# A change to a kernel

A Trainium2 kernel in raw Bass. Each change is traced through the code before it is run; then its result is given, and at the end why.

## The inputs

From the reference program:

~~~python
D_MODEL = 1024
BATCH = 1
SEQ = 256
DEPTH = 2
N_A_LAYERS = DEPTH // 2
N_B_LAYERS = DEPTH - N_A_LAYERS
CONV_WIDTH = 31
FOX_HEADS = 16
FOX_HEAD_DIM = D_MODEL // FOX_HEADS
MEM_LEN = 256
MEM_HEADS = 4
MEM_HEAD_DIM = D_MODEL // MEM_HEADS
D_FF = 4 * D_MODEL
Q_BLOCK = 128
RMS_EPS = 1e-6
LN_EPS = 1e-5
DEPTH_2 = 1
GLA_HEADS = 4
GLA_DK = D_MODEL // 16
GLA_DV = D_MODEL // 8
GLA_LOWRANK = 16
GLA_TAU = 16.0
GLA_CHUNK = 64
MOBA_HEADS = 4
MOBA_DH = 128
MOBA_BLOCK = 256
MOBA_TOPK = 3
MOBA_QCHUNK = 32
NUM_BUCKETS = 32
MAX_DISTANCE = 128
MAX_EXACT = NUM_BUCKETS // 2
D_FF_2 = 2816
FFN_RES = 0.5
EPS = 1e-6
N_MOD = 9
GLA_QK_W = GLA_HEADS * GLA_DK
GLA_V_W = GLA_HEADS * GLA_DV
MOBA_W = MOBA_HEADS * MOBA_DH
IN_SIZES = (GLA_QK_W, GLA_QK_W, GLA_V_W, GLA_LOWRANK, GLA_V_W, MOBA_W, MOBA_W, MOBA_W, D_MODEL, D_MODEL)
IN_WIDTH = sum(IN_SIZES)
_drawn_inputs = setup_inputs
def setup_inputs(seed=0):
    out = dict(first_inputs(seed))
    for name, value in second_inputs(seed + 1).items():
        if name != "x":
            out[name + "_2"] = value
    return out
def setup_inputs(seed=0):
    import zlib
    import numpy as np
    out = dict(_drawn_inputs(seed))
    spreads = {}
    factors = {'norm_mix_g': 2.958,
     'norm_mem_g': 8.0,
     'norm_memsrc_g': 8.0,
     'conv_pw1_b': 7.222,
     'conv_dw_b': 3.766,
     'conv_ln_g': 2.925,
     'conv_ln_b': 8.0,
     'kv_norm_g': 5.936,
     'b_ada_2': 6.522,
     'norm_ff1_2': 7.2,
     'norm_mix_2': 4.668,
     'b_gla_lr_2': 8.0,
     'gla_norm_2': 8.0,
     'rel_bias_2': 4.323,
     'norm_ff2_2': 7.532}
    for name, (base, spread) in spreads.items():
        noise = np.random.default_rng([zlib.crc32(name.encode()), seed]).standard_normal(out[name].shape)
        drawn = base * np.exp(spread * noise) if base else spread * noise
        out[name] = __import__('jax').numpy.asarray(drawn.astype(out[name].dtype))
    for name, factor in factors.items():
        out[name] = (out[name] * factor).astype(out[name].dtype)
    return out
~~~

## The kernel

This version passes the check below. Parts that the changes do not touch are left out, as marked.

~~~python
from contextlib import ExitStack
import numpy as np
import concourse.bass as bass
from concourse import mybir
F32 = mybir.dt.float32
F32R = mybir.dt.float32r
BF16 = mybir.dt.bfloat16
ACT = mybir.ActivationFunctionType
ALU = mybir.AluOpType
AX = mybir.AxisListType
P = 128
D = 1024
T = 256
KT = D // P
PAIRS = KT // 2
TT = T // P
FF = 4096
KF = FF // P
# ... lines 19 to 30 left out
NL = len(LEVELS)
SEGMENT = KT
# ... lines 33 to 38 stand in the diff
COLUMNS = [
    ("mix0", KT), ("mix1", KT), ("memq0", KT), ("memq1", KT), ("src0", KT), ("src1", KT),
# ... lines 41 to 87 left out
OPEN = ["foxo"]
TILEWISE = [name for name in RESIDUALS if name not in OPEN]
LAST = PAIRS - 1
# ... lines 91 to 115 left out
FOLDED = ["fox", "ffa", "mixn", "ffb", "final2"]
# ... lines 117 to 154 left out
def program(nc, dram, out):
    ctx = ExitStack()
    with ctx:
        cursor = [-(-nc.sbuf_base // 32) * 32]
        def place(name, shape, dt=F32, at=None):
            size = int(np.prod(shape[1:])) * (2 if dt == BF16 else 4)
            if at is None:
                at = cursor[0]
                cursor[0] += -(-size // 32) * 32
            return nc.alloc_sbuf_tensor_at(name, shape, dt, offset=at)
        raw = place("raw", [P, RING, KT * 256])
        wsplit = place("wsplit", [P, RING, 2, KT * 256], F32R)
# ... lines 167 to 173 stand in the diff
        rstd = place("rstd", [P, T])
        var = place("var", [P, T])
        cols = place("cols", [P, NCOL])
        mod = place("mod", [P, N_MOD * KT])
        cact = place("cact", [P, D])
        ones = place("ones", [P, P])
# ... lines 180 to 194 stand in the diff
        mk0 = phased("mk0", [P, KT, T], 24)
        mv0 = phased("mv0", [P, TT, D], 32)
# ... lines 197 to 203 left out
        spill = phased("spill", [P, 2, 2 * T], 59)
# ... lines 205 to 211 stand in the diff
        fk = phased("fk", [P, KT, T], 48)
        fv = phased("fv", [P, TT, D], 56)
        fo = phased("fo", [P, 2, KT, T], 40, F32R)
# ... lines 215 to 220 stand in the diff
        mq1 = phased("mq1", [P, KT, T], 40)
        inT = phased("inT", [P, 16, T], 0)
        inV = phased("inV", [P, TT, D], 16)
# ... lines 224 to 234 left out
        lmask = phased("lmask", [P, NL + 1, P], 58.5)
# ... lines 236 to 243 stand in the diff
        def pb(name, shape):
# ... lines 245 to 252 left out
        def S(name):
            if name not in sems:
                sems[name] = ctx.enter_context(nc.semaphore(name))
            return sems[name]
# ... lines 257 to 265 left out
        def groups(eng, n_chunks, body, unroll=RING, lead=0, tail=0, begun=0):
            first = lead
            last = max(first, (n_chunks - tail) // unroll * unroll)
            if last - first < 2 * unroll:
                first = last = begun
# ... lines 271 to 288 left out
        def _(sp):
# ... lines 290 to 305 left out
            sp.dma_start(mem_h[1][:], dram["memT"]).then_inc(S("mem_loaded"), 16)
# ... lines 307 to 333 left out
        def _(pe):
# ... lines 335 to 337 left out
            def acc_free(st, a, known_a):
# ... lines 339 to 341 left out
                    pe.wait_ge(S("memory_kept"), a + (st.base - KT - 1))
# ... lines 343 to 349 stand in the diff
                return nc.tensor.matmul(dst[:, 0:T], lo_w, h[:, 0, :], start=False, stop=stop,
# ... lines 351 to 370 left out
            def split_values():
                st = STAGE["memv1"]
                for c in range(st.chunks):
                    weights_ready(st, c)
                    pe.wait_ge(S("memory_kept"), 3 * (KT // 2) + c - 1)
                    for kt in range(KT):
                        if c == 0:
                            pe.wait_ge(S("mem_lo"), kt // 2 + 1)
# ... lines 379 to 385 stand in the diff
                        if c == 0 and kt == KT // 2 - 1:
# ... lines 387 to 433 left out
            def linear(name, h, ready, after=None, steps=False, parts=False, begun=()):
# ... lines 435 to 502 left out
                def part(c, p):
# ... lines 504 to 542 left out
            def norm_sums(name, pairs=range(PAIRS), filler=0):
                q = norm_index(name)
                first = LAST - 1 if name in FOLDED else 0
# ... lines 546 to 602 left out
            def attention(name, q, k, v, prob, probT, extra, dh, ready, leads=(), between={}, values_ready={}):
# ... lines 604 to 626 left out
                def queries(kt):
                    first = P * kt if causal else 0
                    return first, T * kt - first
                def turn(h):
# ... lines 631 to 634 left out
                    for kt in range(TT):
                        first, at = queries(kt)
# ... lines 637 to 640 left out
                def values(h):
# ... lines 642 to 650 left out
                    for dt in range(max(1, dh // P)):
                        for kt in range(TT):
                            first, at = queries(kt)
# ... lines 654 to 769 left out
            def fox_values(s):
# ... lines 771 to 774 left out
                for kt in range(TT):
                    first, at = P * kt, P * kt
# ... lines 777 to 912 left out
            attention("moba", inT[:, 8:12, :], inT[:, 12:16, :],
# ... lines 914 to 916 left out
                      between={0: lambda: gate_chunk(5, 5), 1: lambda: gate_chunk(6, 6),
                               2: lambda: gate_chunk(7, 7, span=([4, 5, 6, 7], True, False)),
# ... lines 919 to 926 stand in the diff
            linear("gu2", hA, pair_ready(norm_base("ffb")))
            residual("dn2", hid, {c: [(S("gu2_lo"), c + 1)] for c in range(KF2)}, "final2")
        @block.scalar
        def _(act):
            def wait(sem, value):
                act.wait_ge(S(sem), value)
            def split_hi(st, c, known):
# ... lines 934 to 938 left out
                nc.scalar.activation(wsplit[:, slot, 0, 0:elems_of(n)], raw[:, slot, 0:elems_of(n)],
                                     ACT.Copy).then_inc(S("w_hi"), 1)
            def low(st, a, known_a, width=T):
# ... lines 942 to 979 left out
            def memory_out(name, dest, after=None):
                st = STAGE[name]
                for c in range(st.chunks):
                    n = st.base + c
                    wait("native_done" if st.native else "chunk_done", n + 1)
                    nc.scalar.activation(dest(c), acc[:, n % 2, :, 0:T], ACT.Copy).then_inc(S("memory_kept"), 1)
# ... lines 986 to 991 left out
            def norm_root(name):
# ... lines 993 to 995 left out
                if name == "ffa":
                    inverse_root("norm_root", 2 * q, stat[:, 1, :], rstd[:], 1 / D, col("eps_sq"))
                else:
                    inverse_root("norm_root", 2 * q, stat[:, 0, :], root_of(name), 1 / D, col("rms_eps"))
            def norm_hi(name, dest, which=0, shift=None, pairs=range(PAIRS)):
                nb = norm_base(name) + PAIRS * which
                for p in pairs:
# ... lines 1003 to 1009 stand in the diff
                        if single and j == 0:
                            wait("first_h", SINGLE.index(name) + 1)
# ... lines 1012 to 1018 stand in the diff
                    last.then_inc(S("norm_hi"), 1)
# ... lines 1020 to 1022 left out
            def norm(name, src, ready, dests, shift=None):
# ... lines 1024 to 1026 left out
                for i, dest in enumerate(dests):
                    norm_hi(name, dest, i, shift)
            def residual(name, norm_name, dests, shift=None):
# ... lines 1030 to 1033 left out
                def last_tiles():
                    q = norm_index(norm_name)
                    for j in range(2 if deferred else 0):
                        kt = 2 * LAST + j
                        if j == 0:
# ... lines 1039 to 1045 stand in the diff
                        if j == 0:
                            wait("x_tile", TILEWISE.index(name) + 1)
                        else:
                            for sem, value in ready(LAST):
# ... lines 1050 to 1052 left out
                        elif j == 0:
                            wait("norm_stat", stat_count(q) + LAST - 1)
                        nc.scalar.activation(aux[:, square_at(norm_name, LAST), j, :], x[:, kt, :],
# ... lines 1056 to 1078 left out
                if norm_name == "ffa":
                    wait("norm_var", norm_index("ffa") + 1)
                    inverse_root("out1_root", 0, stat[:, 0, :], aux[:, 0, 1, :], 1 / D, col("rms_eps"))
                for i, dest in enumerate(dests):
                    norm_hi(norm_name, dest, i, shift)
            def hidden_hi(name, dest):
                def post(c, known):
# ... lines 1086 to 1095 stand in the diff
                hi = hidden_hi(up, hid)
                n = STAGE[up].chunks
                linear(up, post=lambda c, known: hi(c - 1, known - 1) if known >= 1 else None,
                       flush=lambda: hi(n - 1, n - 1))
            def gated_feed_forward(gu):
                hi = hidden_hi(gu, hid)
                n = STAGE[gu].chunks
                def post(c, known):
                    if known >= 1:
                        hi(c - 1, known - 1)
# ... lines 1106 to 1110 left out
            def attention(name, scale, prob, probT, dest, leads=(), between={}):
                _, n_heads, n_groups = next(a for a in ATTENTIONS if a[0] == name)
                b, gb = head_base(name)
                per_group = n_heads // n_groups
                tiles = 2 if name.startswith("mem") else 1
                def exps(h):
                    wait("att_max", 2 * (b + h + 1))
                    if h >= 2:
                        wait("att_turn", b + h - 1)
                    for qt in range(TT):
                        at = 2 * h + qt
                        last = nc.scalar.activation(prob[:, h % 2, qt, :], score[:, h % 2, qt, :], ACT.Exp,
                                                    bias=small[:, 1, at:at + 1], scale=scale,
                                                    accum_out=small[:, 2, at:at + 1])
                    last.then_inc(S("att_exp"), 1)
                def out_hi(g):
                    wait("att_out", b + per_group * (g + 1))
                    nc.scalar.activation(dest(g * tiles, tiles), stat[:, 0:tiles, :], ACT.Copy).then_inc(S("att_hi"), 1)
                leads = list(leads) + [None] * 3
                for i in range(3):
                    if leads[i]:
                        leads[i]()
                    if i < 2:
                        exps(i)
                for h in range(n_heads):
                    wait("att_turn", b + h + 1)
                    if h >= 2:
                        wait("att_out", b + h - 1)
                    src, dst = turned[:], probT[:, h % 2, :, :]
                    if name in ("fox", "moba"):
                        used = T + P
                        src = src.rearrange("p a t -> p (a t)")[:, 0:used]
                        dst = dst.rearrange("p a t -> p (a t)")[:, 0:used]
                    nc.scalar.activation(dst, src, ACT.Copy).then_inc(S("att_turned"), 1)
                    if h + 2 < n_heads:
                        exps(h + 2)
                    if h in between:
                        between[h]()
                    if (h + 1) % per_group == 0:
# ... lines 1150 to 1156 stand in the diff
                nc.scalar.activation(za_, z, ACT.Abs).then_inc(S(sem + "_ln"), 1)
                wait(sem + "_ln", 1)
# ... lines 1159 to 1165 left out
            def memory_gain(layer, kts):
                for kt in kts:
                    if layer == 0:
                        wait("mem_scaled", kt // 2 + 1)
                    else:
                        wait("mem_h", kt + 1)
                    nc.scalar.activation(mem_h[layer][:, kt, :], mem_h[1][:, kt, :], ACT.Copy,
                                         scale=col(f"src{layer}", kt)).then_inc(S("mem_h"), 1)
# ... lines 1174 to 1192 left out
            nc.scalar.activation(ident_bf[:], ident[:], ACT.Copy).then_inc(S("ident_bf"), 1)
            def copy_biases(c):
                row = rel_rows[:, c, :]
                wait("rel_made", c + 1)
                nc.scalar.activation(row, turned[:].rearrange("p a t -> p (a t)"),
                                     ACT.Copy, scale=float(P) ** 0.5).then_inc(S("rel_copied"), 1)
# ... lines 1199 to 1223 left out
            def ln_root():
                wait("log_table", LN_TABLE)
                wait("ln_stat", 2)
# ... lines 1227 to 1233 stand in the diff
                    wait("ln_lo", p - 1)
                for j in range(2):
# ... lines 1236 to 1238 left out
                    last = nc.scalar.activation(tsum[:, p % 2, j, :], conv[:, kt, :], ACT.Identity,
# ... lines 1240 to 1248 left out
            beside = {
# ... lines 1250 to 1253 left out
                (1, 0): lambda: (ln_silu(0), ln_silu(1), ln_hi(0)),
                (1, 1): lambda: (pw2_hi(0), ln_silu(2), ln_hi(1)),
                (1, 2): lambda: (pw2_hi(1), ln_silu(3)),
                (1, 3): lambda: (ln_hi(2), ln_hi(3), pw2_hi(2), pw2_hi(3)),
            }
            memory_out("memk0", lambda c: mk0[:, 2 * c:2 * c + 2, :], copy_biases)
# ... lines 1260 to 1266 stand in the diff
            for i in range(2):
                act.wait_ge(spilled[i], 16 * KT // 2)
            residual("pw2", "memq0", [hA])
            memory_attention(0, prob0, probT0, hM)
            residual("memo0", "ff0", [hA])
            feed_forward("up0")
            residual("down0", "fox", [hA])
            norm_hi("fox", hB, 1, pairs=[0, 1])
# ... lines 1275 to 1302 left out
            def fox_turned(h):
# ... lines 1304 to 1306 left out
                nc.scalar.activation(probT1[:, h % 2, :, :].rearrange("p a t -> p (a t)")[:, 0:T + P],
                                     turned[:].rearrange("p a t -> p (a t)")[:, 0:T + P],
                                     ACT.Copy).then_inc(S("att_turned"), 1)
# ... lines 1310 to 1312 left out
            for s in range(FOX_PAIRS):
# ... lines 1314 to 1323 left out
                nc.scalar.activation(fo[:, 0, s, :], stat[:, 0, :], ACT.Copy).then_inc(S("att_hi"), 1)
# ... lines 1325 to 1335 left out
            nc.scalar.activation(gain_sq[:], gain_sq[:], ACT.Identity, bias=col("rms_eps")).then_inc(S("gain_sq"), 1)
# ... lines 1337 to 1362 left out
            def behind_mixing(stage):
                def post(c, known):
# ... lines 1365 to 1370 left out
                    elif stage == "ingates" and c == VALUES_AT:
# ... lines 1372 to 1374 left out
                        nc.scalar.activation(o_gla[:], score[:].rearrange("p a b t -> p (a b) t"),
                                             ACT.Copy).then_inc(S("gla_kept"), 1)
                        wait("gla_scores", NL + 2)
                        act.dma_start(toep[:], skewed).then_inc(S("toep_loaded"), 16)
                    elif stage == "ingates" and c == ROOT_AT:
                        wait("gla_var", 2)
                        inverse_root("gla_root", 0, tsum[:], aux[:])
                return post
            skewed = bass.AP(tensor=skew_dram.tensor, offset=P - 1,
# ... lines 1384 to 1387 left out
            for c in range(ROOT_AT):
# ... lines 1389 to 1397 stand in the diff
            hi = hidden_hi("branch", hM)
            def branch(c, known):
                wait("acc_summed", STAGE["ingates"].acc_base + c + 1)
                nc.scalar.activation(gates[:, c, :, :], gates[:, c, :, :], ACT.Sigmoid).then_inc(S("gate_ready"), 1)
                if known >= 1:
                    hi(c - 1, known - 1)
            st = STAGE["branch"]
            linear("branch", post=branch, flush=lambda: hi(KT - 1, KT - 1), late=True)
# ... lines 1406 to 1410 left out
        def _(dve):
# ... lines 1412 to 1415 left out
            def split_lo(st, c, known):
# ... lines 1417 to 1420 left out
                V.tensor_tensor(wsplit[:, slot, 1, 0:e], raw[:, slot, 0:e], wsplit[:, slot, 0, 0:e].bitcast(F32),
                                ALU.subtract).then_inc(S("w_lo"), 1)
# ... lines 1423 to 1433 left out
            def linear(name, dest=None, before=None, early=None, post=None, flush=None, width=T, straight=False,
                       steps=False, combine=None, urgent=None, split=True):
                st = STAGE[name]
                def body(c, known):
# ... lines 1438 to 1445 left out
                    elif last:
                        if known == 0 and name in DEFERRED:
                            wait("norm_lo", norm_base(DEFERRED[name]) + PAIRS)
# ... lines 1449 to 1469 left out
            def operand_h(norm_name, p, src, gain):
                if p >= 2:
                    wait("norm_lo", norm_base(norm_name) + p - 1)
                for j in range(2):
                    kt = 2 * p + j
                    last = V.tensor_scalar(tsum[:, p % 2, j, :], src[:, kt, :], gain(kt), None, ALU.mult)
# ... lines 1476 to 1483 stand in the diff
                def add(a, ka, part, scalars, op):
                    par = (st.acc_base + ka) % 2
                    halves = open_acc(st, a) if name in OPEN else acc[:, par, :, part * T:(part + 1) * T]
                    if scalars is None:
                        pair = x[:, 2 * a:2 * a + 2, :]
                        return V.tensor_tensor(pair, pair, halves, ALU.add)
                    for j in range(2):
                        kt = 2 * a + j
                        last = V.scalar_tensor_tensor(out=x[:, kt, :], in0=halves[:, j, :], scalar=scalars(kt),
                                                      in1=x[:, kt, :], op0=op, op1=ALU.add)
                    return last
                def last_tile(a, ka, j, scalars):
# ... lines 1496 to 1509 left out
                    if operand:
# ... lines 1511 to 1515 left out
                        h, dest = tsum[:, a % 2, j, :], operand[1]
                        V.tensor_scalar(h, x[:, kt, :], operand[2](kt), None,
                                        ALU.mult).then_inc(S("norm_h" if j else "tile_h"), 1)
                        for low in range(2 * j):
                            if low == 0:
# ... lines 1521 to 1528 stand in the diff
                    if a != LAST or name not in TILEWISE:
                        wait("chunk_done", (a + 1) * st.per_acc + st.base)
                    if a == LAST and name in TILEWISE:
                        if operand:
                            wait("norm_lo", norm_base(operand[0]) + LAST - 1)
                        for j in range(1 if st.per_acc > 1 else 0, 2):
                            last_tile(a, ka, j, first)
                        return
                    if name in OPEN:
                        add(a, ka, 0, first, ALU.add if bias else ALU.mult).then_inc(S("acc_summed"), 1)
                    else:
                        add(a, ka, 0, first, ALU.add if bias else ALU.mult).then_inc(S("x_half"), 1)
# ... lines 1541 to 1546 left out
                def weigh(p):
                    wait("gain_sq", 2)
                    for q in range(0 if p == 1 else p, p + 1):
                        if q >= 1:
                            wait("weighted", q)
                        for j in range(2):
# ... lines 1553 to 1555 left out
                            else:
                                last = V.scalar_tensor_tensor(out=lowp[:, j, :], in0=squares, scalar=weight,
# ... lines 1558 to 1586 left out
            def norm_scale(name):
                q = norm_index(name)
                wait("norm_root", 2 * q + 1)
                if name == "ffa":
                    V.tensor_scalar(var[:], stat[:, 1, :], 1.0 / D, RMS_EPS * RMS_EPS, ALU.mult, ALU.add).then_inc(S("norm_var"), 1)
                else:
                    V.tensor_scalar(var[:], stat[:, 0, :], 1.0 / D, RMS_EPS, ALU.mult, ALU.add).then_inc(S("norm_var"), 1)
# ... lines 1594 to 1597 left out
            def norm_apply(name, src, dest, gain, which=0, shift=None, pairs=range(PAIRS)):
# ... lines 1599 to 1608 stand in the diff
                    if p == 0 and single:
                        wait("first_hi", SINGLE.index(name) + 1)
                        lo_tile(0).then_inc(S("first_lo"), 1)
                        wait("norm_hi", nb + 1)
                        lo_tile(1).then_inc(S("norm_lo"), 1)
# ... lines 1614 to 1621 stand in the diff
                    last.then_inc(S("norm_lo"), 1)
                for p in pairs:
                    if which or p >= 2:
                        wait("norm_lo", nb + p - 1)
                    for j in range(2):
                        kt = 2 * p + j
                        last = V.scalar_tensor_tensor(out=tsum[:, p % 2, j, :], in0=src[:, kt, :], scalar=gain(kt),
# ... lines 1629 to 1642 left out
            def norm_in_place(name, sem):
                norm_scale(name)
                for p in range(PAIRS):
                    for j in range(2):
                        kt = 2 * p + j
                        last = V.scalar_tensor_tensor(out=x[:, kt, :], in0=x[:, kt, :],
# ... lines 1649 to 1651 left out
            def lo_of(name, dest, pair):
                def lo(c, known):
# ... lines 1654 to 1664 stand in the diff
                st = STAGE[up]
                lo = lo_of(up, hid, True)
                def square(c, known):
                    par = (st.acc_base + known) % 2
                    t = tsum[:, par, :, :]
                    wait("acc_summed", c + (st.acc_base + 1))
                    V.scalar_tensor_tensor(out=t, in0=t, scalar=0.0, in1=t, op0=ALU.max, op1=ALU.mult).then_inc(S(f"{up}_r"), 1)
                linear(up, early=lambda c, known: lo(c - 1, known - 1) if known >= 1 else None, post=square,
                       flush=lambda: lo(st.chunks - 1, st.chunks - 1))
                add_to_x(down)
            def gated_feed_forward(gu, dn, gain, ahead=None, beside={}):
                st = STAGE[gu]
                lo = lo_of(gu, hid, False)
# ... lines 1678 to 1699 left out
            def attention(name, scale, prob, dest, leads=(), between={}):
                _, n_heads, n_groups = next(a for a in ATTENTIONS if a[0] == name)
                b, gb = head_base(name)
                per_group = n_heads // n_groups
                tiles = 2 if name.startswith("mem") else 1
                def largest(h):
                    wait("att_scores", b + h + 1)
                    V.tensor_reduce(small[:, 0, 2 * h:2 * h + 2], score[:, h % 2, :, :], AX.X, ALU.max).then_inc(S("att_max"), 1)
                    wait("att_max", 2 * (b + h) + 1)
                    V.tensor_scalar(small[:, 1, 2 * h:2 * h + 2], small[:, 0, 2 * h:2 * h + 2], -scale, None,
                                    ALU.mult).then_inc(S("att_max"), 1)
                def normalise(h):
                    wait("att_exp", b + h + 1)
                    V.reciprocal(small[:, 3, 2 * h:2 * h + 2], small[:, 2, 2 * h:2 * h + 2]).then_inc(S("att_inv"), 1)
                    wait("att_inv", b + h + 1)
                    V.tensor_tensor(prob[:, h % 2, :, :], prob[:, h % 2, :, :],
                                    small[:, 3, 2 * h:2 * h + 2].unsqueeze(2).to_broadcast([P, TT, T]),
                                    ALU.mult).then_inc(S("att_prob"), 1)
                def out_lo(g):
                    wait("att_hi", gb + g + 1)
                    V.tensor_tensor(dest(1, g * tiles, tiles), stat[:, 0:tiles, :],
                                    dest(0, g * tiles, tiles).bitcast(F32), ALU.subtract).then_inc(S("att_lo"), 1)
                leads = list(leads) + [None] * 3
                for i in range(2):
                    if leads[i]:
                        leads[i]()
                    largest(i)
                normalise(0)
                if leads[2]:
                    leads[2]()
                for h in range(n_heads):
                    if h + 1 < n_heads:
                        normalise(h + 1)
                    if h + 2 < n_heads:
                        largest(h + 2)
                    if h in between:
                        between[h]()
# ... lines 1737 to 1743 stand in the diff
                          leads=[lambda: (chunk(0, 0), chunk(1, 1)), lambda: chunk(2, 2), lambda: chunk(3, 3)])
# ... lines 1745 to 1799 left out
            for c in range(KT):
                expand(c)
                if c == 5:
                    norm_scale("mem")
                    for p in range(PAIRS):
                        m = mem_h[1][:, 2 * p:2 * p + 2, :]
                        V.tensor_tensor(m, m, spread(mu[:], 2), ALU.mult).then_inc(S("mem_scaled"), 1)
            conv_taps(KT * TAPS, KT)
            def ln_fold(into, first, second, done):
                V.tensor_tensor(tsum[:, into, :, :], first, second, ALU.add).then_inc(S("ln_folded"), 1)
# ... lines 1810 to 1812 left out
            ln_fold(1, conv[:, 4:6, :], conv[:, 6:8, :], 2)
# ... lines 1814 to 1821 stand in the diff
            wait("ln_mean", 1)
            for p in range(PAIRS):
                c2 = conv[:, 2 * p:2 * p + 2, :]
                V.tensor_tensor(c2, c2, spread(mu[:], 2), ALU.subtract).then_inc(S("ln_centred"), 1)
# ... lines 1826 to 1830 left out
            ln_fold(0, tsum[:, 0, :, :], tsum[:, 1, :, :], LN_SQUARES)
            split_lo(STAGE["memv1"], 2, 2)
            wait("ln_root", 1)
            V.tensor_scalar(var[:], stat[:, 0, :], 1.0 / D, LN_EPS, ALU.mult, ALU.add).then_inc(S("ln_var"), 1)
            wait("ln_var", 1)
            wait("ln_root", 2)
            wait("ln_centred", PAIRS)
# ... lines 1838 to 1845 stand in the diff
                                ALU.mult).then_inc(S("ln_r"), 1)
# ... lines 1847 to 1852 left out
            ln_lo(0)
# ... lines 1854 to 1888 left out
            V.scalar_tensor_tensor(out=small[:, 3, :], in0=small[:, 0, :], scalar=0.0, in1=small[:, 1, :],
                                   op0=ALU.min, op1=ALU.subtract).then_inc(S("logf_ready"), 1)
# ... lines 1891 to 1896 left out
            V.tensor_tensor(negc[0:HEADS, :], turned[0:HEADS, 0, :], negc_part[0:HEADS, 0, :],
                            ALU.subtract).then_inc(S("negc_rest"), 1)
# ... lines 1899 to 1901 left out
            V.tensor_tensor(negc_part[0:HEADS, 2, :], negc[0:HEADS, :], negc_part[0:HEADS, 1, :],
                            ALU.subtract).then_inc(S("negc_ready"), 1)
# ... lines 1904 to 1931 left out
            for s in range(FOX_PAIRS):
# ... lines 1933 to 1947 left out
                V.tensor_tensor(fo[:, 1, s, :], stat[:, 0, :], fo[:, 0, s, :].bitcast(F32),
                                ALU.subtract).then_inc(S("att_lo"), 1)
# ... lines 1950 to 1970 left out
            def final1_root():
                wait("out1_root", 1)
                V.tensor_scalar(aux[:, 1, 1, :], stat[:, 0, :], 1.0 / D, RMS_EPS, ALU.mult, ALU.add).then_inc(S("out1_var"), 1)
# ... lines 1974 to 1976 left out
            def final1_pair(p):
                for kt in (2 * p, 2 * p + 1):
                    last = V.scalar_tensor_tensor(out=x[:, kt, :], in0=x[:, kt, :], scalar=col("final1", kt),
# ... lines 1980 to 1997 left out
            def behind_incols(c, known):
# ... lines 1999 to 2001 left out
                elif c == 1:
                    wait("lr_z_ln", 3)
                    V.scalar_tensor_tensor(out=loga[:], in0=loga[:], scalar=0.0, in1=za[:],
                                           op0=ALU.min, op1=ALU.subtract).then_inc(S("loga_ready"), 1)
# ... lines 2006 to 2055 left out
            def gla_gate():
                wait("gla_kept", 1)
                V.tensor_tensor(of, of, auxf, ALU.mult).then_inc(S("gla_norm"), 1)
                wait("gla_norm", 1)
                V.scalar_tensor_tensor(out=of, in0=of, scalar=col("gla"), in1=inT[:, 4:8, :].rearrange("p a t -> p (a t)"),
# ... lines 2061 to 2070 stand in the diff
                               2: gla_gate, 3: lambda: (gla_lo(), gate_chunk(7, 7))})
            lo = lo_of("branch", hM, False)
            st = STAGE["branch"]
            for c in range(KT):
                par = (st.acc_base + c) % 2
                t = tsum[:, par, :, :]
# ... lines 2077 to 2110 left out
        def _(pool):
# ... lines 2112 to 2114 left out
            wait("norm_lo", norm_base("fox") + PAIRS)
# ... lines 2116 to 2130 left out
    before = (i[:, None] <= i[None, :]).astype(np.float32)
# ... lines 2132 to 2191 left out
    for layer in range(2):
# ... lines 2193 to 2237 left out
~~~

## The check

Each version is built for the chip and then run in the instruction-level simulator with its race detector on. The run must end, and the outputs must be finite and agree with the reference within bounds. A version can fail by a data race, a semaphore race, a deadlock, NaN or inf, wrong values, a read of memory that it has not written, or a refusal by the build. The simulator fills memory that was never written with NaN and refuses most reads of bytes that still belong to an earlier tile.

## Change 1, to the kernel above

~~~diff
--- before.py
+++ after.py
@@ -33,6 +33,8 @@
 N_MOD = 9
 HALF = D // 2
 SKEW = 512
+LOW_AT = T + 8
+PITCH = 2 * T + 8
 BUCKETS = 32
 MEMORY = ["memk0", "memv0", "memk1", "memv1"]
 NATIVE = ["pw1", "memk0", "memv0", "memk1"]
@@ -167,7 +169,10 @@
         x = place("x", [P, KT, T])
         rel_rows = place("rel_rows", [P, G_HEADS, SKEW], at=cursor[0])
         hA_at = cursor[0]
-        hA = place("hA", [P, KT, 2 * T], F32R)
+        operand = place("operand", [P, KT, PITCH], F32R)
+        wide = operand[:]
+        hA = bass.AP(tensor=wide.tensor, offset=wide.offset,
+                     ap=[list(wide.ap[0]), [PITCH, KT], [LOW_AT, 2], [1, T]])
         tsum = place("tsum", [P, 2, 2, T])
         aux = place("aux", [P, 2, 2, T])
         lowp = place("lowp", [P, 2, T])
@@ -180,15 +185,16 @@
         ident = place("ident", [P, P])
         ident_bf = place("ident_bf", [P, P], BF16)
         mask_bf = place("mask_bf", [P, 2 * P], BF16)
-        ones_bf = place("ones_bf", [P, P], BF16)
         small = place("small", [P, 4, TT * HEADS])
         ada_w = place("ada_w", [P, 2, HALF])
         region = cursor[0]
         KB = 1024
         def phased(name, shape, kb, dt=F32):
             return place(name, shape, dt, at=region + int(kb * KB))
-        hid = phased("hid", [P, KF, 2 * T], 0, F32R)
-        hM = phased("hM", [P, KT, 2 * T], 0, F32R)
+        def halves(t):
+            return t.rearrange("p k (s t) -> p k s t", s=2)
+        hid = halves(phased("hid", [P, KF, 2 * T], 0, F32R)[:])
+        hM = halves(phased("hM", [P, KT, 2 * T], 0, F32R)[:])
         pw1_h = place("pw1_h", [P, KT, T], at=hA_at)
         gain_sq = place("gain_sq", [P, KT, P], at=hA_at)
         mem_h = [phased("mem_h0", [P, KT, T], 0), phased("mem_h1", [P, KT, T], 16)]
@@ -205,7 +211,7 @@
         mq0 = phased("mq0", [P, KT, T], 40)
         prob0 = phased("prob0", [P, 2, TT, T], 49)
         probT0 = phased("probT0", [P, 2, TT, T], 53)
-        hB = phased("hB", [P, KT, 2 * T], 0, F32R)
+        hB = halves(phased("hB", [P, KT, 2 * T], 0, F32R)[:])
         mk1 = phased("mk1", [P, KT, T], 24)
         mv1 = phased("mv1", [P, KT // 2, TT, T], 32)
         fq = phased("fq", [P, KT, T], 40)
@@ -215,6 +221,7 @@
         negc_row = phased("negc_row", [P, FOX_PAIRS, T], 24, BF16)
         tri = phased("tri", [P, TT, T], 32)
         negc = phased("negc", [P, T], 34)
+        ones_bf = phased("ones_bf", [P, P], 37, BF16)
         negc_part = phased("negc_part", [P, 3, T], 35, BF16)
         prob1 = phased("prob1", [P, 2, TT, T], 16)
         probT1 = phased("probT1", [P, 2, TT, T], 20)
@@ -236,8 +243,8 @@
         glrT = phased("glrT", [32, T], 62.5)
         o_gla = phased("o_gla", [P, G_HEADS, T], 48)
         toep = phased("toep", [P, G_HEADS, 3 * P], 42)
-        mo = phased("mo", [P, 2, D], 16, F32R)
-        gl = phased("gl", [P, 4, 2 * T], 40, F32R)
+        mo = halves(phased("mo", [P, 2, D], 16, F32R)[:, :, 0:2 * T])
+        gl = halves(phased("gl", [P, 4, 2 * T], 40, F32R)[:])
         prob2 = phased("prob2", [P, 2, TT, T], 54)
         probT2 = phased("probT2", [P, 2, TT, T], 58)
         assert region + 64 * KB <= nc.sbuf_usable_end, (region + 64 * KB, nc.sbuf_usable_end)
@@ -343,7 +350,7 @@
                 elif st.acc_base + known_a >= 2:
                     pe.wait_ge(S("acc_summed"), a + (st.acc_base - 1))
             def tile_of(hl):
-                return lambda kt: hl[:, kt, :].rearrange("p (s t) -> p s t", s=2)
+                return lambda kt: hl[:, kt, :, :]
             def block_cols(dst, w, lo_w, h, start, stop):
                 nc.tensor.matmul(dst.rearrange("p (s t) -> p s t", s=2), w, h, start=start, stop=False,
                                  skip_group_check=True)
@@ -379,7 +386,7 @@
                         w, lo_w = (wsplit[:, c, i, kt * T:(kt + 1) * T] for i in range(2))
                         for tt in range(TT):
                             dst = acc[:, c % 2, tt, 0:T]
-                            hi, lo = (hA[:, kt, i * T + tt * P:i * T + (tt + 1) * P] for i in range(2))
+                            hi, lo = (hA[:, kt, i, tt * P:(tt + 1) * P] for i in range(2))
                             nc.tensor.matmul(dst, hi, w, start=kt == 0, stop=False, skip_group_check=True)
                             nc.tensor.matmul(dst, hi, lo_w, start=False, stop=False, skip_group_check=True)
                             mm = nc.tensor.matmul(dst, lo, w, start=False, stop=kt == KT - 1, skip_group_check=True)
@@ -919,8 +926,7 @@
                                3: lambda: gate_chunk(7, 7, span=([0, 1, 2, 3], False, True))})
             gb = head_base("moba")[1]
             def branch_tile(kt):
-                hl = gl[:, kt, :] if kt < 4 else mo[:, kt - 4, 0:2 * T] if kt in (4, 5) else hA[:, kt, :]
-                return hl.rearrange("p (s t) -> p s t", s=2)
+                return gl[:, kt, :, :] if kt < 4 else mo[:, kt - 4, :, :] if kt in (4, 5) else hA[:, kt, :, :]
             linear("branch", branch_tile, {0: [(S("gla_lo"), 1)], 4: [(S("att_lo"), gb + 1)], 5: [(S("att_lo"), gb + 2)],
                                   6: [(S("att_lo"), gb + 3)], 7: [(S("att_lo"), gb + 4)]})
             residual("out", hM, {c: [(S("branch_lo"), c + 1)] for c in range(KT)}, "ffb")
@@ -1003,7 +1009,7 @@
                     single = p == 0 and which == 0 and name in SINGLE
                     if shift is None and not single:
                         wait("norm_h", nb + p + 1)
-                        nc.scalar.activation(dest[:, 2 * p:2 * p + 2, 0:T], tsum[:, p % 2, :, :],
+                        nc.scalar.activation(dest[:, 2 * p:2 * p + 2, 0, :], tsum[:, p % 2, :, :],
                                              ACT.Copy).then_inc(S("norm_hi"), 1)
                         continue
                     for j in range(2):
@@ -1012,7 +1018,7 @@
                         else:
                             wait("norm_h", nb + p + 1)
                         at = 0 if shift is None else shift + 2 * p + j
-                        last = nc.scalar.activation(dest[:, 2 * p + j, 0:T], tsum[:, p % 2, j, :], ACT.Identity,
+                        last = nc.scalar.activation(dest[:, 2 * p + j, 0, :], tsum[:, p % 2, j, :], ACT.Identity,
                                                     bias=0.0 if shift is None else mod[:, at:at + 1])
                         if single and j == 0:
                             last.then_inc(S("first_hi"), 1)
@@ -1039,7 +1045,7 @@
                             wait("tile_h", TILED_OPERANDS.index(norm_name) + 1)
                         else:
                             wait("norm_h", norm_base(norm_name) + PAIRS)
-                        nc.scalar.activation(dests[0][:, kt, 0:T], tsum[:, LAST % 2, j, :],
+                        nc.scalar.activation(dests[0][:, kt, 0, :], tsum[:, LAST % 2, j, :],
                                              ACT.Copy).then_inc(S("norm_hi" if j else "tile_hi"), 1)
                     for j in range(2):
                         kt = 2 * LAST + j
@@ -1086,10 +1092,10 @@
                     wait(f"{name}_r", c + 1)
                     par = (STAGE[name].acc_base + known) % 2
                     if dest is hid and name.startswith("up"):
-                        out_ap = hid[:].rearrange("p (c j) t -> p c j t", j=2)[:, c, :, 0:T]
+                        out_ap = hid.rearrange("p (c j) s t -> p c j s t", j=2)[:, c, :, 0, :]
                         nc.scalar.activation(out_ap, tsum[:, par, :, :], ACT.Copy).then_inc(S(f"{name}_hi"), 1)
                     else:
-                        nc.scalar.activation(dest[:, c, 0:T], tsum[:, par, 0, :],
+                        nc.scalar.activation(dest[:, c, 0, :], tsum[:, par, 0, :],
                                              ACT.Copy).then_inc(S(f"{name}_hi"), 1)
                 return post
             def feed_forward(up):
@@ -1150,7 +1156,7 @@
                         out_hi(h // per_group)
             def memory_attention(layer, prob, probT, dest):
                 chunk = linear(f"memq{layer}", steps=True)
-                attention(f"mem{layer}", 1 / 16, prob, probT, lambda at, n: dest[:, at:at + n, 0:T],
+                attention(f"mem{layer}", 1 / 16, prob, probT, lambda at, n: dest[:, at:at + n, 0, :],
                           leads=[lambda: (chunk(0, 0), chunk(1, 1)), lambda: chunk(2, 2), lambda: chunk(3, 3)])
             def log_sigmoid(z, za_, zl_, sem, first):
                 wait(sem, first)
@@ -1227,7 +1233,7 @@
                 inverse_root("ln_root", 0, stat[:, 0, :], rstd[:], 1 / D, col("ln_eps"))
             def ln_hi(p):
                 wait("ln_r", p + 1)
-                nc.scalar.activation(hM[:, 2 * p:2 * p + 2, 0:T], tsum[:, p % 2, :, :], ACT.Copy).then_inc(S("ln_hi"), 1)
+                nc.scalar.activation(hM[:, 2 * p:2 * p + 2, 0, :], tsum[:, p % 2, :, :], ACT.Copy).then_inc(S("ln_hi"), 1)
             def ln_silu(p):
                 wait("ln_y", p + 1)
                 if p >= 2:
@@ -1260,7 +1266,7 @@
             memory_out("memv0", lambda c: mv0[:, :, c * T:(c + 1) * T])
             wait("skew_stored", 16 * G_HEADS)
             for p in range(PAIRS):
-                nc.scalar.activation(hA[:, 2 * p:2 * p + 2, 0:T], mem_h[1][:, 2 * p:2 * p + 2, :],
+                nc.scalar.activation(hA[:, 2 * p:2 * p + 2, 0, :], mem_h[1][:, 2 * p:2 * p + 2, :],
                                      ACT.Copy).then_inc(S("mem_hi"), 1)
             memory_out("memk1", spill_at(0), spill_out(0))
             memory_out("memv1", spill_at(1), spill_out(1))
@@ -1389,9 +1395,9 @@
                 gate_chunk(c, c)
             def gla_hi():
                 wait("gla_o", 1)
-                nc.scalar.activation(gl[:, :, 0:T], o_gla[:], ACT.Copy).then_inc(S("gla_hi"), 1)
+                nc.scalar.activation(gl[:, :, 0, :], o_gla[:], ACT.Copy).then_inc(S("gla_hi"), 1)
             attention("moba", float(P) ** -0.5, prob2, probT2,
-                      lambda at, n: mo[:, at:at + 1, 0:T] if at < 2 else hA[:, 4 + at:5 + at, 0:T],
+                      lambda at, n: mo[:, at:at + 1, 0, :] if at < 2 else hA[:, 4 + at:5 + at, 0, :],
                       leads=[None, lambda: gate_chunk(3, 3), lambda: gate_chunk(4, 4)],
                       between={0: lambda: gate_chunk(5, 5), 1: lambda: gate_chunk(6, 6),
                                2: gla_hi, 3: lambda: gate_chunk(7, 7)})
@@ -1476,8 +1482,8 @@
                 last.then_inc(S("norm_h"), 1)
             def operand_lo(norm_name, p, dest):
                 wait("norm_hi", norm_base(norm_name) + p + 1)
-                V.tensor_tensor(dest[:, 2 * p:2 * p + 2, T:2 * T], tsum[:, p % 2, :, :],
-                                dest[:, 2 * p:2 * p + 2, 0:T].bitcast(F32), ALU.subtract).then_inc(S("norm_lo"), 1)
+                V.tensor_tensor(dest[:, 2 * p:2 * p + 2, 1, :], tsum[:, p % 2, :, :],
+                                dest[:, 2 * p:2 * p + 2, 0, :].bitcast(F32), ALU.subtract).then_inc(S("norm_lo"), 1)
             def add_to_x(name, gain=None, bias=None, operand=None):
                 st = STAGE[name]
                 n = LAST * TILEWISE.index(name) if name not in OPEN else 0
@@ -1521,8 +1527,8 @@
                                 wait("tile_hi", i + 1)
                             else:
                                 wait("norm_hi", norm_base(operand[0]) + PAIRS)
-                            V.tensor_tensor(dest[:, 2 * a + low, T:2 * T], tsum[:, a % 2, low, :],
-                                            dest[:, 2 * a + low, 0:T].bitcast(F32),
+                            V.tensor_tensor(dest[:, 2 * a + low, 1, :], tsum[:, a % 2, low, :],
+                                            dest[:, 2 * a + low, 0, :].bitcast(F32),
                                             ALU.subtract).then_inc(S("norm_lo" if low else "tile_lo"), 1)
                 def combine(a, ka):
                     first = bias or gain
@@ -1599,10 +1605,10 @@
                 nb = norm_base(name) + PAIRS * which
                 single = which == 0 and name in SINGLE
                 def lo_tile(kt):
-                    t, hi = tsum[:, kt // 2 % 2, kt % 2, :], dest[:, kt, 0:T].bitcast(F32)
+                    t, hi = tsum[:, kt // 2 % 2, kt % 2, :], dest[:, kt, 0, :].bitcast(F32)
                     if shift is None:
-                        return V.tensor_tensor(dest[:, kt, T:2 * T], t, hi, ALU.subtract)
-                    return V.scalar_tensor_tensor(out=dest[:, kt, T:2 * T], in0=t,
+                        return V.tensor_tensor(dest[:, kt, 1, :], t, hi, ALU.subtract)
+                    return V.scalar_tensor_tensor(out=dest[:, kt, 1, :], in0=t,
                                                   scalar=mod[:, shift + kt:shift + kt + 1], in1=hi,
                                                   op0=ALU.add, op1=ALU.subtract)
                 def lo(p):
@@ -1614,8 +1620,8 @@
                         return
                     wait("norm_hi", nb + p + 1)
                     if shift is None:
-                        last = V.tensor_tensor(dest[:, 2 * p:2 * p + 2, T:2 * T], tsum[:, p % 2, :, :],
-                                               dest[:, 2 * p:2 * p + 2, 0:T].bitcast(F32), ALU.subtract)
+                        last = V.tensor_tensor(dest[:, 2 * p:2 * p + 2, 1, :], tsum[:, p % 2, :, :],
+                                               dest[:, 2 * p:2 * p + 2, 0, :].bitcast(F32), ALU.subtract)
                     else:
                         for j in range(2):
                             last = lo_tile(2 * p + j)
@@ -1654,11 +1660,11 @@
                     wait(f"{name}_hi", c + 1)
                     par = (STAGE[name].acc_base + known) % 2
                     if pair:
-                        d = hid[:].rearrange("p (c j) t -> p c j t", j=2)[:, c, :, :]
-                        V.tensor_tensor(d[:, :, T:2 * T], tsum[:, par, :, :], d[:, :, 0:T].bitcast(F32),
+                        d = hid.rearrange("p (c j) s t -> p c j s t", j=2)[:, c, :, :, :]
+                        V.tensor_tensor(d[:, :, 1, :], tsum[:, par, :, :], d[:, :, 0, :].bitcast(F32),
                                         ALU.subtract).then_inc(S(f"{name}_lo"), 1)
                     else:
-                        V.tensor_tensor(dest[:, c, T:2 * T], tsum[:, par, 0, :], dest[:, c, 0:T].bitcast(F32),
+                        V.tensor_tensor(dest[:, c, 1, :], tsum[:, par, 0, :], dest[:, c, 0, :].bitcast(F32),
                                         ALU.subtract).then_inc(S(f"{name}_lo"), 1)
                 return lo
             def feed_forward(up, down):
@@ -1737,7 +1743,7 @@
                     if (h + 1) % per_group == 0:
                         out_lo(h // per_group)
             def in_hl(dest, first):
-                return lambda part, at, n: dest[:, first + at:first + at + n, part * T:(part + 1) * T]
+                return lambda part, at, n: dest[:, first + at:first + at + n, part, :]
             def memory_attention(layer, queries, prob, dest):
                 chunk = plain(f"memq{layer}", queries, steps=True)
                 attention(f"mem{layer}", 1 / 16, prob, in_hl(dest, 0),
@@ -1814,8 +1820,8 @@
             ln_fold(0, tsum[:, 0, :, :], tsum[:, 1, :, :], LN_MEAN)
             for p in range(PAIRS):
                 wait("mem_hi", p + 1)
-                V.tensor_tensor(hA[:, 2 * p:2 * p + 2, T:2 * T], mem_h[1][:, 2 * p:2 * p + 2, :],
-                                hA[:, 2 * p:2 * p + 2, 0:T].bitcast(F32), ALU.subtract).then_inc(S("mem_lo"), 1)
+                V.tensor_tensor(hA[:, 2 * p:2 * p + 2, 1, :], mem_h[1][:, 2 * p:2 * p + 2, :],
+                                hA[:, 2 * p:2 * p + 2, 0, :].bitcast(F32), ALU.subtract).then_inc(S("mem_lo"), 1)
             split_lo(STAGE["memv1"], 0, 0)
             wait("ln_stat", 1)
             V.tensor_scalar(mu[:], stat[:, 0, :], 1.0 / D, None, ALU.mult).then_inc(S("ln_mean"), 1)
@@ -1838,8 +1844,8 @@
             newton("ln_rstd", 0, var[:], rstd[:], mu[:])
             def ln_lo(p):
                 wait("ln_hi", p + 1)
-                V.tensor_tensor(hM[:, 2 * p:2 * p + 2, T:2 * T], tsum[:, p % 2, :, :],
-                                hM[:, 2 * p:2 * p + 2, 0:T].bitcast(F32), ALU.subtract).then_inc(S("ln_lo"), 1)
+                V.tensor_tensor(hM[:, 2 * p:2 * p + 2, 1, :], tsum[:, p % 2, :, :],
+                                hM[:, 2 * p:2 * p + 2, 0, :].bitcast(F32), ALU.subtract).then_inc(S("ln_lo"), 1)
             def ln_product(p):
                 wait("ln_sig", p + 1)
                 V.tensor_tensor(tsum[:, p % 2, :, :], tsum[:, p % 2, :, :], aux[:, p % 2, :, :],
@@ -2061,10 +2067,10 @@
                                        op0=ALU.mult, op1=ALU.mult).then_inc(S("gla_o"), 1)
             def gla_lo():
                 wait("gla_hi", 1)
-                V.tensor_tensor(gl[:, :, T:2 * T], o_gla[:], gl[:, :, 0:T].bitcast(F32), ALU.subtract).then_inc(S("gla_lo"), 1)
+                V.tensor_tensor(gl[:, :, 1, :], o_gla[:], gl[:, :, 0, :].bitcast(F32), ALU.subtract).then_inc(S("gla_lo"), 1)
             def moba_out(part, at, n):
-                hl = mo[:, at:at + 1, :] if at < 2 else hA[:, 4 + at:5 + at, :]
-                return hl[:, :, part * T:(part + 1) * T]
+                hl = mo[:, at:at + 1, :, :] if at < 2 else hA[:, 4 + at:5 + at, :, :]
+                return hl[:, :, part, :]
             attention("moba", float(P) ** -0.5, prob2, moba_out,
                       leads=[None, lambda: gate_chunk(3, 3), lambda: gate_chunk(4, 4)],
                       between={0: lambda: (gate_chunk(5, 5), gla_newton()), 1: lambda: gate_chunk(6, 6),
~~~

### Trace

1. The hunks, in order.
- 33: adds `LOW_AT` = 256+8 = 264 and `PITCH` = 520.
- 167: `hA` becomes an access pattern over a new tensor `operand`, [P, 8, 520] F32R.
- 180/215: `ones_bf` leaves the permanent area and goes to the region at 37 KB. `hid` and `hM` become four-dimensional views.
- 205, 236: the same view for `hB`, `mo`, `gl`.
- 343, 379, 919: TensorE reads by `[:, kt, s, :]`.
- 1003 to 1389: ScalarE writes half 0 by index.
- 1476 to 2061: VectorE reads half 0 and writes half 1 by index.
- No semaphore, count or PSUM bank changes.

2. Space. `operand` takes 8·520·4 = 16640 bytes, which is 520·32, so it needs no padding. The old `hA` took 8·512·4 = 16384. Growth is 256 bytes. `ones_bf` was [128, 128] BF16, 256 bytes, also a multiple of 32, and no longer advances `cursor`. The net is 0, so `region` is the same byte as before and `assert region + 64 * KB <= nc.sbuf_usable_end` sees the same numbers. Buffers between the two shift together by 256.

3. Bounds and legality of the `hA` pattern. Its dims are `list(wide.ap[0])`, [520, 8], [264, 2], [1, 256]. The last element is 7·520+264+255 = 4159 of a 4160-element row. The partition dim is copied from the tensor, so it steps one whole row; the Trainium skill's page "SBUF — State Buffer" requires that dim 0 alone carries partitions, and later steps here stay inside the row. Elements are 4 bytes and all offsets are whole elements from a 32-byte aligned base. Half 0 of tile 0 is elements 0..255, half 1 is 264..519, tile 1 starts at 520. No halves overlap; elements 256..263 are a gap.

4. Is the gap ever read? `tile_of` yields `hl[:, kt, :, :]`, pattern [264, 2][1, 256], so the moving operand has 512 elements and skips the gap. The output `dst.rearrange("p (s t) -> p s t", s=2)` is [2, 256] over 512 fp32, one bank. The low-weight matmul uses `h[:, 0, :]`, 256 columns, into `dst[:, 0:T]`. `split_values` uses `hA[:, kt, i, tt * P:(tt + 1) * P]`: for i=1, tt=1 that is elements 392..519 of the tile, previously 384..511, the same half. The unwritten gap is not read by these lines.

5. The converted writers. For p=0, `dest[:, 2 * p:2 * p + 2, 0, :]` is tiles 0 and 1, shape [P, 2, 256], matching `tsum[:, p % 2, :, :]`; for p=1 tiles 2, 3; for p=3 tiles 6, 7. `operand_lo`, `lo_tile` and `last_tile` write half 1 of the same tiles with half 0 bitcast to F32. The `norm_hi` and `norm_lo` increments are untouched. `mem_hi`/`mem_lo` cover p=0..3 likewise.

6. `hid`: "p (c j) s t -> p c j s t" with j=2 splits 32 tiles into 16 pairs; `[:, c, :, 0, :]` is [P, 2, 256], and c=15 gives tiles 30, 31. `lo_of` takes `[:, c, :, :, :]` then `d[:, :, 1, :]`, the same bytes as `T:2 * T` before. `if dest is hid` compares the one object bound in `program`, which `feed_forward` passes, so the branch is still taken.

7. `mo`: [P, 2, 1024] sliced to 512 and split has steps 1024, 256, 1. `moba_out(1, 0, 1)` gives `mo[:, 0:1, :, :][:, :, 1, :]`, [P, 1, 256], against `stat[:, 0:1, :]`. For at=2, `hA[:, 6:7]`; at=3, `hA[:, 7:8]`; `branch_tile(6)` and `(7)` read those. `gl[:, :, 0, :]` is [P, 4, 256] against `o_gla`. Shapes agree.

8. Name clashes. `add` assigns its own local `halves`, and `add_to_x` has a parameter `operand`. Both only shadow within those functions, and neither needs the outer name there.

9. Overlays at `hA_at`. Tiles now start at 2080·kt bytes. `pw1_h` and `rel_rows` end at 8192; tile 3 spans 6240..8319 and tile 4 starts at 8320, so the same tiles 0 to 3 overlap. But tile 0 now reaches 2079, 32 bytes into `rel_rows` row 1. Could row 1 still be live? The first `hA` write follows `wait("skew_stored", 16 * G_HEADS)`, which asks for all four rows' full DMA counts. That closes it for all rows.

10. `gain_sq` holds rows of 512 bytes to 4096. Tile 0's low half, 1056..2079, now touches row 4, formerly under tile 1 only. Could an ffa operand write hit row 4 before it is used? In the `ffa` path `inverse_root("norm_root", 2 * q, stat[:, 1, :], ...)` precedes `norm_hi`, and it uses the completed sum that the weighted squares feed. The eight rows are spent before tile 0 is written. Loading of `gain_sq` over an older `hA` touches tiles 0 and 1 as before (4096 < 4160).

11. `ones_bf` at 37 KB occupies 37..37.25. Neighbours of its phase: `tri` 32..34, `negc` 34..35, `negc_part` is 3·256·2 = 1536 bytes, 35..36.5, and `fq`/`fo` begin at 40. `prob1`, `probT1` and `negc_row` end at 28. So nothing printed of that phase shares the bytes. Other phases do: `mv0` 32..40, `hid` 0..64, and `mv1` 32..40.

12. Who writes `ones_bf`, and when? An early fill would be overwritten by `mv0` and `hid`; a fill after down0 would be safe. The writing line is left out. The Pool program has `wait("norm_lo", norm_base("fox") + PAIRS)`, a point past the last down0 read of `hid`, since that last low tile derives from down0's sums. The remaining Pool lines are left out, as is the PE read.

13. The other end: `mv1` is loaded over 37 KB by left-out lines. The load of `mk1` overlays `negc_row` (24..28), the likely partner of `ones_bf`, and `mv1` overlays `tri` and `negc_part`; whether its wait also covers the last read of `ones_bf` is not printed. Nothing printed shows the load too early, or the fill too early.

14. Weighing. Layout, shapes, bounds, space and overlays close on printed lines. The riskiest new access is the read of `ones_bf` in reused memory: its room is closed by `fo`/`fq` at 40 and `negc_part` ending at 36.5, while its fill and last read rest on left-out lines. No printed line shows a fault, so the forecast is a pass, with a residue for overwritten or racing `ones_bf`.

Verdict before the run: it passes the check (chance of passing: 68 in 100).

### Result

The version passed the check.

## Why change 1 passed

A near version read memory that it had not written, or went out of bounds:

~~~text
RuntimeError: Attempt to read data for sbuf tensor inV_103 (id: 60) accessed memory that's potentially conflicting with
  - mo_119 (line 166, 
~~~

From that version to this one:

~~~diff
--- before.py
+++ after.py
@@ -193,7 +193,7 @@
             return place(name, shape, dt, at=region + int(kb * KB))
         def halves(t):
-            return t[:].rearrange("p k (s t) -> p k s t", s=2)
-        hid = halves(phased("hid", [P, KF, 2 * T], 0, F32R))
-        hM = halves(phased("hM", [P, KT, 2 * T], 0, F32R))
+            return t.rearrange("p k (s t) -> p k s t", s=2)
+        hid = halves(phased("hid", [P, KF, 2 * T], 0, F32R)[:])
+        hM = halves(phased("hM", [P, KT, 2 * T], 0, F32R)[:])
         pw1_h = place("pw1_h", [P, KT, T], at=hA_at)
         gain_sq = place("gain_sq", [P, KT, P], at=hA_at)
@@ -212,5 +212,5 @@
         prob0 = phased("prob0", [P, 2, TT, T], 49)
         probT0 = phased("probT0", [P, 2, TT, T], 53)
-        hB = halves(phased("hB", [P, KT, 2 * T], 0, F32R))
+        hB = halves(phased("hB", [P, KT, 2 * T], 0, F32R)[:])
         mk1 = phased("mk1", [P, KT, T], 24)
         mv1 = phased("mv1", [P, KT // 2, TT, T], 32)
@@ -244,6 +244,6 @@
         o_gla = phased("o_gla", [P, G_HEADS, T], 48)
         toep = phased("toep", [P, G_HEADS, 3 * P], 42)
-        mo = halves(phased("mo", [P, 2, 2 * T], 16, F32R))
-        gl = halves(phased("gl", [P, 4, 2 * T], 40, F32R))
+        mo = halves(phased("mo", [P, 2, D], 16, F32R)[:, :, 0:2 * T])
+        gl = halves(phased("gl", [P, 4, 2 * T], 40, F32R)[:])
         prob2 = phased("prob2", [P, 2, TT, T], 54)
         probT2 = phased("probT2", [P, 2, TT, T], 58)
~~~

The rule comes from the message: a read of `inV` is refused when its bytes now belong to `mo`. The place most easily broken is the `mo` line. `inV` is [P, TT, D] at 16 KB: token tile 0 fills 16 to 20 KB, tile 1 fills 20 to 24 KB.

The near version packed `mo` as [P, 2, 2 * T]. Its tile 0 took 16 to 18 KB and its tile 1 took 18 to 20 KB, which are columns 512 to 1023 of `inV` token tile 0. The message names these two tensors, though not the columns.

The passing line, `phased("mo", [P, 2, D], 16, F32R)[:, :, 0:2 * T]`, keeps a row of 4096 bytes. The `mo` tiles land at 16 to 18 KB and 20 to 22 KB, columns 0 to 511 of each token tile. These are the bytes the kernel before the change used through `0:2 * T`.

Likely columns 512 onward hold the MoBA values, still read by later heads after `moba_out` writes head 1; the value operand of `attention("moba", ...)` is left out. The padded `hA` holds because every printed access indexes the halves, so the gap is not read there.

On a chip. No chip run of this version is shown, and a pass in the simulator leaves that open.

The trace in hindsight. The forecast was right. Steps 3 to 6 hold: the padded `hA` bounds and the converted halves recount correctly. They did not test the `mo` row pitch, which separates the near version from this one.

Step 7 gave the right `mo` steps, 1024, 256, 1, but tested only shapes, not which `inV` bytes they spare.

Step 14 is false in "Layout, shapes, bounds, space and overlays close on printed lines": `mo` over `inV` was tested in no step, and steps 12 and 13 left the `ones_bf` overlay open.

Steps 12 and 13 rested on left-out lines for the fill and reads of `ones_bf`. The pass settles that doubt for the simulator only.

To carry over. When a buffer view is reshaped over memory another tensor still uses, recompute the byte range of each row against the columns still to be read; a tighter row pitch can move a later row onto live data.
